# A change to a kernel

A Trainium2 kernel in Tile. Each change is traced through the code before it is run; then its result is given, and at the end why.

## The inputs

From the reference program:

~~~python
D_MODEL = 1024
BATCH = 1
SEQ = 2048
DEPTH = 1
GRID_W = 64
MIX_WIDTH = 2 * D_MODEL
HG_WIDTH = MIX_WIDTH // 2
HG_HEAD_DIM = 128
HG_HEADS = HG_WIDTH // HG_HEAD_DIM
HG_CHUNK = 32
NA_WIDTH = MIX_WIDTH - HG_WIDTH
NA_HEAD_DIM = 64
NA_HEADS = NA_WIDTH // NA_HEAD_DIM
NA_ROWS_MAX = 8
NA_KC = 16
NA_SPAN = 2 * NA_KC
IN_COLS = 5 * HG_WIDTH + 4 * NA_WIDTH
ADA_COLS = 3 * D_MODEL
DEEPNORM_ALPHA = (2 * DEPTH) ** 0.25
DEEPNORM_BETA = (8 * DEPTH) ** -0.25
LN_EPS = 1e-5
RMS_EPS = 1e-6
kernel_name = "hymba_hgrn2_natten_deepnorm_encoder"
_drawn_inputs = setup_inputs
def setup_inputs(seed: int = 0) -> dict:
    key = jax.random.key(seed)
    ks = jax.random.split(key, 12)
    f32 = jnp.float32
    x = jax.random.normal(ks[0], (BATCH, SEQ, D_MODEL), f32)
    c = jax.random.normal(ks[1], (BATCH, D_MODEL), f32)
    ada_w = jax.random.normal(ks[2], (DEPTH, D_MODEL, ADA_COLS), f32) * D_MODEL ** -0.5
    ada_b = jax.random.normal(ks[3], (DEPTH, ADA_COLS), f32) * 0.02
    w_in = jax.random.normal(ks[4], (DEPTH, D_MODEL, IN_COLS), f32) * D_MODEL ** -0.5
    lb_logits = jax.random.normal(ks[5], (2, DEPTH, HG_WIDTH), f32)
    hg_norm_g = 1.0 + 0.02 * jax.random.normal(ks[6], (DEPTH, HG_HEAD_DIM), f32)
    rpb = jax.random.normal(ks[7], (DEPTH, NA_HEADS, 2 * NA_ROWS_MAX - 1, 2 * NA_KC - 1), f32) * 0.1
    w_out = jax.random.normal(ks[8], (DEPTH, MIX_WIDTH, D_MODEL), f32) * (MIX_WIDTH ** -0.5 * DEEPNORM_BETA)
    ln_g = 1.0 + 0.02 * jax.random.normal(ks[9], (DEPTH, D_MODEL), f32)
    ln_b = 0.02 * jax.random.normal(ks[10], (DEPTH, D_MODEL), f32)
    return {"x": x, "c": c, "ada_w": ada_w, "ada_b": ada_b, "w_in": w_in, "lb_logits": lb_logits,
            "hg_norm_g": hg_norm_g, "rpb": rpb, "w_out": w_out, "ln_g": ln_g, "ln_b": ln_b}
def setup_inputs(seed=0):
    import zlib
    import numpy as np
    out = dict(_drawn_inputs(seed))
    spreads = {}
    factors = {'ada_b': 4.584, 'hg_norm_g': 68.912, 'rpb': 62.222, 'ln_g': 22.032, 'ln_b': 23.242}
    for name, (base, spread) in spreads.items():
        noise = np.random.default_rng([zlib.crc32(name.encode()), seed]).standard_normal(out[name].shape)
        drawn = base * np.exp(spread * noise) if base else spread * noise
        out[name] = __import__('jax').numpy.asarray(drawn.astype(out[name].dtype))
    for name, factor in factors.items():
        out[name] = (out[name] * factor).astype(out[name].dtype)
    return out
~~~

## The kernel

This version passes the check below. Parts that the changes do not touch are left out, as marked.

~~~python
import math
from contextlib import ExitStack, contextmanager
import concourse.bass as bass
import concourse.tile as tile
from concourse import mybir
from concourse.masks import make_identity
from concourse._compat import with_exitstack
F32 = mybir.dt.float32
F32R = mybir.dt.float32r
U32 = mybir.dt.uint32
AF = mybir.ActivationFunctionType
ALU = mybir.AluOpType
PSUM = bass.MemoryType.PSUM
D = 1024
SEQ = 2048
P = 128
KT = D // P
HALF = 1024
GRP = 512
NHEAD = 8
NPAIR = 8
GW = 64
BIG = -1.0e30
ECAP = 1.0e18
ALPHA = 2.0 ** 0.25
LN_EPS = 1e-5
PRI = 1500
RMS_EPS = 1e-6
KS = (0, 8, 24, 32)
@with_exitstack
def body(ctx: ExitStack, tc: tile.TileContext, t):
    nc = tc.nc
    dve, act, pool, pe = nc.vector, nc.scalar, nc.gpsimd, nc.tensor
    dma = nc.sync.dma_start
    x, out = t["x"], t["out"]
    cp = ctx.enter_context(tc.tile_pool(name="cp", bufs=1))
    pp = ctx.enter_context(tc.tile_pool(name="pp", bufs=2, space=PSUM))
# ... lines 38 to 49 stand in the diff
            return t[name]
# ... lines 51 to 57 stand in the diff
    sg_d = [dram(f"sgd{i}", (P, HALF)) for i in range(NHEAD)]
    nq_d = [dram(f"nq{i}", (P, 512)) for i in range(NPAIR)]
# ... lines 60 to 67 stand in the diff
        cnt[0] += 1
        f = sys._getframe(1)
        while f.f_code.co_name in ("ps", "short", "tl", "ot", "evac", "back"):
# ... lines 71 to 76 stand in the diff
    def ps(tag="mx"):
# ... lines 78 to 84 stand in the diff
    make_identity(nc, ident)
    ones = cp.tile([P, P], F32, name="ones")
    pool.memset(ones, 1.0)
    mska = cp.tile([P, P], F32, name="mska")
    dma(mska, t["mska"])
    mskd = cp.tile([P, 2, 32], F32, name="mskd")
    dma(mskd, t["mskd"])
    msks = cp.tile([P, 32], F32, name="msks")
    dma(msks, t["msks"])
    pdb = [cp.tile([P, 2 * P], F32, name=f"pdb{i}") for i in range(2)]
    for b in pdb:
        pool.memset(b, 0.0)
    pd_i = [0]
    eps_ln = cp.tile([P, 1], F32, name="eps_ln")
# ... lines 99 to 148 stand in the diff
        dve.tensor_scalar(v, var, scale, epst, op0=ALU.mult, op1=ALU.add)
        l = cp.tile([P, n], F32, tag="rs_l", name=nm("l"), bufs=4)
        act.activation(l, v, AF.Ln)
        act.activation(dst, l, AF.Exp, scale=-0.5)
        dve.tensor_mul(l, dst, dst)
        dve.tensor_mul(l, l, v)
        dve.tensor_scalar(l, l, -0.5, 1.5, op0=ALU.mult, op1=ALU.add)
        dve.tensor_mul(dst, dst, l)
    def ln_tile(src, dst):
        st = cp.tile([P, 2, 6], F32, tag="bnst", name=nm("bnst"), bufs=4)
        for i in range(2):
            dve.bn_stats(st[:, i, :], src[i])
        mv = cp.tile([P, 2], F32, tag="bnmv", name=nm("bnmv"), bufs=4)
        dve.bn_aggr(mv, st)
        r = cp.tile([P, 1], F32, tag="bnr", name=nm("bnr"), bufs=4)
        rstd_of(r, mv[:, 1:2], LN_EPS, 1.0)
        for i in range(2):
            dve.tensor_scalar(dst[i], src[i], mv[:, 0:1], r, op0=ALU.subtract, op1=ALU.mult)
    def xhat_tiles(g):
        xs = []
        for i in range(4):
            xt = [tl("x"), tl("x")]
            r0 = g * GRP + i * P
            for a in range(2):
                dma(xt[a], x[r0:r0 + P, a * 512:(a + 1) * 512])
            ln_tile(xt, xt)
# ... lines 175 to 181 stand in the diff
        act.activation(tmp, pt, AF.Identity, scale=scale1[:, k:k + 1], bias=shift[:, k:k + 1])
        dve.tensor_copy(hi, tmp)
        e_lo.tensor_tensor(lo, tmp, hi, op=ALU.subtract)
    hts = {}
    def h_alloc():
        for g in range(2):
# ... lines 188 to 219 stand in the diff
    l1m = cp.tile([P, 16], F32, name="l1m")
# ... lines 221 to 233 stand in the diff
    dma(normg, t["hg_norm_g"])
    sfb = [cp.tile([P, P], F32, name=f"sfb{u}") for u in range(NHEAD)]
    def sigmoid(e):
        dve.tensor_scalar_min(e, e, ECAP)
        act.activation(e, e, AF.Ln, bias=1.0)
        act.activation(e, e, AF.Exp, scale=-1.0)
    def rms_out(u, g, o_sb, sg, tok):
        sq = tl("t")
        act.activation(sq, o_sb, AF.Square)
        pss = ps("ss")
        pe.matmul(pss, ones, sq, start=True, stop=True)
        r = tl("t")
        act.activation(r, pss, AF.Ln, scale=1.0 / 128.0, bias=eps_rms)
        act.activation(r, r, AF.Exp, scale=-0.5)
        dve.tensor_mul(r, r, o_sb)
        yv = tl("t")
        pool.tensor_tensor(yv, r, sg, op=ALU.mult)
        dma(yT[u][:, tok:tok + 512], yv)
    def v4(tl, b):
        return tl.rearrange("p (n c) -> p n c", c=b)
    def hgrn_proj(u, half):
        st = {"e": {}, "q": [], "vt": [], "sg": []}
        for d, c0 in ((0, 2048), (1, 3072)):
            pz = proj((c0 + u * P) // P)
            with tc.high_priority(offset=PRI):
                for g in range(2):
                    e = tl("e")
                    act.activation(e, pz[g], AF.Exp, scale=-1.0)
                    st["e"][d, g] = e
        pq = proj(u)
        with tc.high_priority(offset=PRI):
            for g in range(2):
                q = tl("q")
                dve.tensor_copy(q, pq[g])
                st["q"].append(q)
        pi = proj((1024 + u * P) // P)
        with tc.high_priority(offset=PRI):
            for g in range(2):
                v = tl("vt")
                act.activation(v, pi[g], AF.Copy)
                st["vt"].append(v)
        pg = proj((4096 + u * P) // P)
        for g in range(2):
            with tc.high_priority(offset=PRI):
                gt = tl("gt")
                act.activation(gt, pg[g], AF.Copy, scale=normg[:, 0:1])
                r = tl("gt")
                act.activation(r, pg[g], AF.Exp, scale=-1.0)
            sigmoid(r)
            sg = tl("sg")
            pool.tensor_tensor(sg, gt, r, op=ALU.mult)
            st["sg"].append(sg)
        return st
    def hgrn(u, half, st):
        zs, qs, vts, sgs = st["e"], st["q"], st["vt"], st["sg"]
        S = {}
        if half == 1:
            S[0, 0] = sfb[u]
        ubs, decs, qibs, os_, vs = {}, {}, {}, {}, {}
        decb_all = tl("decb", shape=[P, 8])
        for g in range(2):
            q, vt = qs[g], vts[g]
            pv = ps("tr")
            for b in range(4):
                pe.transpose(pv[:, b * P:(b + 1) * P], vt[:, b * P:(b + 1) * P], ident)
            v = tl("v")
            act.activation(v, pv, AF.Copy)
            cs, ks = {}, {}
            for d in range(2):
                col = d * 8 + u
                e = zs[d, g]
                dve.tensor_scalar_min(e, e, ECAP)
                L = tl("g")
                act.activation(L, e, AF.Ln, bias=1.0)
# ... lines 308 to 313 left out
                for b in range(4):
                    lo, hi = b * P, (b + 1) * P
# ... lines 316 to 322 left out
            for d in range(2):
                c, k = cs[d], ks[d]
                last = 127 if d == 0 else 0
                ei = tl("ei")
                act.activation(ei, c, AF.Exp)
                dec = tl("dec", shape=[P, 4])
# ... lines 329 to 335 left out
                de = tl("de")
# ... lines 337 to 339 left out
                pk = ps("tr")
                for b in range(4):
                    pe.transpose(pk[:, b * P:(b + 1) * P], de[:, b * P:(b + 1) * P], ident)
                ke = tl("ke")
# ... lines 344 to 359 left out
                else:
                    if g == 0:
                        ub = tl("ub")
# ... lines 363 to 368 left out
            for d in range(2):
                c, k = cs[d], ks[d]
                mid = 7 if d == 0 else 8
                d0 = tl("d0")
# ... lines 373 to 378 left out
                for b in range(4):
                    for j in range(4):
                        o0 = b * P + j * 32
                        dst = pb[j * 32:(j + 1) * 32, d * P + b * 32:d * P + (b + 1) * 32]
                        pe.matmul(dst, d0[:, o0:o0 + 32], eq[:, o0:o0 + 32], start=True, stop=True, skip_group_check=True, tile_position=(0, j * 32))
            for w in (16, 32, 64):
# ... lines 385 to 397 left out
                act.activation(xq, xq, AF.Exp)
# ... lines 399 to 401 left out
                for b in range(4):
                    m = max(w, 32)
                    for j in range(P // m):
                        s0 = j * m
                        t0 = s0 if w == 16 else (j ^ 1) * m
                        pe.matmul(pa[s0:s0 + m, b * P + t0:b * P + t0 + m], xk[:, b * P + s0:b * P + s0 + m],
                                  xq[:, b * P + t0:b * P + t0 + m], start=True, stop=True, skip_group_check=True, tile_position=(0, s0))
            pm = tl("pm")
            dve.copy_predicated(v4(pm, P), mska.rearrange("p (o c) -> p o c", o=1).to_broadcast([P, 4, P]).bitcast(U32), v4(pa, P))
            pd = pdb[pd_i[0] % 2]
            pd_i[0] += 1
            for d in range(2):
                dve.copy_predicated(v4(pd[:, d * P:(d + 1) * P], 32), mskd[:, d:d + 1, :].to_broadcast([P, 4, 32]).bitcast(U32), v4(pb[:, d * P:(d + 1) * P], 32))
            ps_ = tl("pd", shape=[P, P])
            dve.tensor_tensor(ps_, pd[:, 0:P], pd[:, P:2 * P], op=ALU.add)
            for j in range(4):
                sl = slice(j * 32, (j + 1) * 32)
                dve.copy_predicated(v4(pm, P)[sl, :, sl], msks[sl].rearrange("p (o c) -> p o c", o=1).to_broadcast([32, 4, 32]).bitcast(U32), v4(ps_, 32)[sl])
            po = ps("po")
            for b in range(4):
# ... lines 422 to 425 left out
                pe.matmul(po[:, sl], v[:, sl], pm[:, sl], start=(b == 0), stop=not (has_f or has_b), skip_group_check=True)
                if has_f:
                    pe.matmul(po[:, sl], S[0, bb], qibs[0, g][:, sl], start=False, stop=not has_b, skip_group_check=True)
            os_[g] = po
        R = None
        if half == 0:
            ds_ = tl("dsuf", shape=[P, 8])
# ... lines 433 to 435 left out
        for g in (1, 0):
            po = os_[g]
            for b in range(3, -1, -1):
                sl = slice(b * P, (b + 1) * P)
                if R is not None:
                    pe.matmul(po[:, sl], R, qibs[1, g][:, sl], start=False, stop=True, skip_group_check=True)
                if half == 0 and g == 0 and b == 0:
                    break
                rn = tl("Sb", shape=[P, P])
                if R is None:
                    dve.tensor_copy(rn, ubs[g][:, sl])
                else:
                    dve.scalar_tensor_tensor(rn, R, decs[1, g][:, b:b + 1], ubs[g][:, sl], op0=ALU.mult, op1=ALU.add)
                R = rn
            ob = tl("t")
            act.activation(ob, po, AF.Copy)
            tk = slice(g * 512, (g + 1) * 512)
            if half == 0:
# ... lines 454 to 456 left out
                for b in range(4):
                    sl = slice(b * P, (b + 1) * P)
                    pool.tensor_scalar(qb[:, sl], qibs[1, g][:, sl], ds_[:, g * 4 + b:g * 4 + b + 1], 1.0, op0=ALU.mult, op1=ALU.mult)
# ... lines 460 to 462 left out
        if half == 1:
            for g in range(2):
                tk = slice(g * 512, (g + 1) * 512)
                qb, o1, sg = tl("cl"), tl("cl"), tl("cl")
                dma(qb, qb_d[u][:, tk])
                dma(o1, op_d[u][:, tk])
                dma(sg, sg_d[u][:, tk])
                po = ps("pc")
# ... lines 471 to 511 stand in the diff
        return bass.AP(tab.tensor, base.offset, [[64, nq], [nrow * 64, 16], [1, n * 64]])
    def load_bias(p, j, kind):
        bt = tl("bias", shape=[P, 15, 2, 32])
        bf = bt.rearrange("p a h k -> p (a h k)")
        jt = JT[j]
        if kind == "mid":
            dma(bf, table_ap(tint[p], 22, jt, 8, 0, 15))
        elif kind == "top":
            dma(bf[0:64, 0:11 * 64], table_ap(tint[p], 22, jt, 4, 4, 11))
            dma(bf[64:128, 0:8 * 64], table_ap(tedge[p], 15, jt, 4, 4, 8))
            pool.memset(bf[64:128, 8 * 64:11 * 64], BIG)
        else:
            pool.memset(bf[0:64, 0:4 * 64], BIG)
            dma(bf[0:64, 4 * 64:12 * 64], table_ap(tedge[p], 15, jt, 4, 0, 8))
            dma(bf[64:128, 0:12 * 64], table_ap(tint[p], 22, jt, 4, 4, 12))
        return bt
    pbuf, pb_i = [], [0]
    def natten_init(n):
        pbuf.clear()
        for i in range(n):
# ... lines 532 to 564 stand in the diff
            av = a.rearrange("p (j r c) -> p j r c", j=4, c=16)
            bv = b.rearrange("p (j r c) -> p j r c", j=4, c=16)
            dve.tensor_copy(av[0:64], rv[0:64])
            dve.tensor_copy(bv[64:128], rv[64:128])
# ... lines 569 to 582 stand in the diff
        def put_k(raw, n, off):
            o, i = slice(off, off + n), slice(0, n)
            dve.tensor_copy(KA[0:64, o], raw[0:64, i])
            dve.tensor_copy(KB[64:128, o], raw[64:128, i])
            act.activation(KA[64:128, o], KA[0:64, o], AF.Copy)
# ... lines 588 to 612 stand in the diff
                ws.append(w)
            for c in range(nr // 4):
                pv = ps("pt")
                for j in range(4):
# ... lines 617 to 638 stand in the diff
        (KA, KB, KL), QS, V, sgs = st["K"], st["Q"], st["V"], st["sg"]
        po = {}
        def tiles(R, j, bt):
            k0, nr = ((0, 11), (4, 15), (12, 15), (20, 12))[R]
            nk = nr * 32
            nch = (nk + P - 1) // P
            pts = []
            for hh in range(2):
                Q, K = (QS[R][hh], (KA, KB)[hh])
                qv = Q[:, j * P:(j + 1) * P]
                kr = (k0 - r_base)
                kv = K.rearrange("p (r c) -> p r c", c=GW)[:, kr:kr + nr, KS[j]:KS[j] + 32]
                lv = KL.rearrange("p (r c) -> p r c", c=GW)[:, kr:kr + nr, KS[j]:KS[j] + 32]
                hs_ = slice(hh * 64, hh * 64 + 64)
                sc = ps("sc")
                pe.matmul(sc[:, 0:nk], qv, kv, start=True, stop=False)
                pe.matmul(sc[:, 0:nk], qv[hs_], lv[hs_], start=False, stop=True)
                s = pbuf[pb_i[0] % len(pbuf)]
                pb_i[0] += 1
                mx = cp.tile([P, 3], F32, tag="mx", name=nm("mx"), bufs=6)
                dve.tensor_tensor_reduce(s[:, 0:nk].rearrange("p (r c) -> p r c", c=32), sc[:, 0:nk].rearrange("p (r c) -> p r c", c=32),
                                         bt[:, 0:nr, hh, :], scale=-0.125, scalar=3.0e38, op0=ALU.add, op1=ALU.min, accum_out=mx[:, 0:1])
                act.activation(s[:, 0:nk], s[:, 0:nk], AF.Exp, scale=-1.0, bias=mx[:, 0:1], accum_out=mx[:, 1:2])
                dve.reciprocal(mx[:, 2:3], mx[:, 1:2])
                pool.tensor_scalar(s[:, 0:nk], s[:, 0:nk], mx[:, 2:3], 1.0, op0=ALU.mult, op1=ALU.mult)
                ptp = ps("pt")
                for c in range(nch):
                    pe.transpose(ptp[:, c * P:(c + 1) * P], s[:, c * P:(c + 1) * P], ident)
                pt = tl("pt")
                if hh == 0:
                    dve.tensor_copy(pt[:, 0:nch * P], ptp[:, 0:nch * P])
                else:
                    act.activation(pt[:, 0:nch * P], ptp[:, 0:nch * P], AF.Copy)
                pts.append(pt)
            c0 = (k0 - r_base) // 4
            for c in range(nch):
                for hh in range(2):
                    hs_ = slice(hh * 64, hh * 64 + 64)
                    pe.matmul(po[R][hs_, j * P:(j + 1) * P], V[c0 + c][:, j * P + hh * 64:j * P + hh * 64 + 64], pts[hh][:, c * P:(c + 1) * P],
                              start=(c == 0), stop=(c == nch - 1), skip_group_check=True, tile_position=(0, hh * 64))
        def finish(R):
            yv = tl("yv")
            y4 = yv.rearrange("p (r j c) -> p j r c", j=4, c=16)
            o4 = po[R].rearrange("p (j r c) -> p j r c", j=4, c=16)[:, :, ::-1, :]
            s4 = sgs[R].rearrange("p (r j c) -> p j r c", j=4, c=16)
            for j in range(4):
                dve.tensor_tensor(y4[:, j], o4[:, j], s4[:, j], op=ALU.mult)
            dma(yT[8 + p][:, R * 512:(R + 1) * 512], yv)
        if half == 0:
            po[0] = ps("po")
# ... lines 689 to 691 left out
        else:
            po[1], po[2] = ps("po"), ps("po")
            for j in range(4):
                bt = load_bias(p, j, "mid")
                tiles(1, j, bt)
                tiles(2, j, bt)
            finish(1)
            finish(2)
            po[3] = ps("po")
# ... lines 701 to 731 stand in the diff
            for k in range(KT):
                a, b = short(F32R), short(F32R)
# ... lines 734 to 757 stand in the diff
        for ki, k in enumerate(KORD):
            for n in range(2):
                hi, lo = tl(f"wh{ki}_{n}", F32R), tl(f"wl{ki}_{n}", F32R)
                raw = ot("wraw", 3)
                dma(raw, t["w_out"][k * P:(k + 1) * P, n * 512:(n + 1) * 512])
                act.activation(hi, raw, AF.Copy)
                (pool if n else dve).tensor_tensor(lo, raw, hi, op=ALU.subtract)
                wo[k, n] = (hi, lo)
# ... lines 766 to 772 stand in the diff
        pzs, xts = {}, {}
# ... lines 774 to 780 stand in the diff
                q4 = KORD[qi_ * 4] // 4
                dma(yr.rearrange("p (a b) -> p a b", b=P), yq[q4][:, :, tk])
                yh, yl = ot("yh", 4, F32R), ot("yl", 4, F32R)
                act.activation(yh, yr, AF.Copy)
                pool.tensor_tensor(yl, yr, yh, op=ALU.subtract)
                for i in range(4):
                    kk = slice(i * P, (i + 1) * P)
                    f, l = (qi_ == 0 and i == 0), (qi_ == 3 and i == 3)
                    for n in range(2):
                        wh, wl = wo[q4 * 4 + i, n]
                        pe.matmul(pz[n], yh[:, kk], wh, start=f, stop=False)
                        pe.matmul(pz[n], yh[:, kk], wl, start=False, stop=False)
                        pe.matmul(pz[n], yl[:, kk], wh, start=False, stop=l)
        def out_fin(tt):
            tk = slice(tt * P, (tt + 1) * P)
            pz = pzs[tt]
# ... lines 797 to 799 left out
            for n in range(2):
                tmp = ot("tmp", 2)
                dve.tensor_tensor(tmp, pz[n], gt[n], op=ALU.mult)
                dve.scalar_tensor_tensor(xt[n], xt[n], ALPHA, tmp, op0=ALU.mult, op1=ALU.add)
            ln_tile(xt, xt)
            for n in range(2):
                pool.tensor_tensor(xt[n], xt[n], lng[n], op=ALU.mult)
                pool.tensor_tensor(xt[n], xt[n], lnb[n], op=ALU.add)
                dma(out[tk, n * 512:(n + 1) * 512], xt[n])
        for tt in range(3):
            out_part(tt, 0, 2)
        for tt in range(3):
            out_part(tt, 2, 4)
            out_fin(tt)
        for tt in range(3, 16):
            out_part(tt, 0, 4)
            out_fin(tt)
def _arrays(inp):
    import numpy as np
# ... lines 819 to 828 stand in the diff
    a["rpb"] = f["rpb"].reshape(2, 120, 31)
    a["w_out"] = f["w_out"].reshape(2 * D, D)
    a["ln_g"] = f["ln_g"].reshape(1, D)
    a["ln_b"] = f["ln_b"].reshape(1, D)
    s = np.arange(P)
    i, j = s[:, None], s[None, :]
    a["mska"] = (i // 16 != j // 16).astype(np.float32)
    i, j = s[:, None] % 32, np.arange(32)[None, :]
# ... lines 837 to 839 left out
    return {k: np.ascontiguousarray(v) for k, v in a.items()}
def kernel(**inputs):
# ... lines 842 to 845 left out
    for name, a in _arrays(inputs).items():
        arrays[f"in_{name}"] = a
        t[name] = nc.dram_tensor(f"in_{name}", a.shape, mybir.dt.from_np(a.dtype), kind="ExternalInput").ap()
    t["out"] = nc.dram_tensor("out_0", (SEQ, D), F32, kind="ExternalOutput").ap()
# ... lines 850 to 852 left out
    return r.results[0]["out_0"].reshape(1, SEQ, D)
~~~

## The check

Each version is built for the chip and then run in the instruction-level simulator with its race detector on. The run must end, and the outputs must be finite and agree with the reference within bounds. A version can fail by a data race, a semaphore race, a deadlock, NaN or inf, wrong values, a read of memory that it has not written, or a refusal by the build. The simulator fills memory that was never written with NaN and refuses most reads of bytes that still belong to an earlier tile. Tile gives a tile its slot at its first write; tiles of one tag take their slots in the order in which the code first writes them, while other ready work may be reordered; a deadlock over slots is found when the kernel is built.

## Change 1, to the kernel above

~~~diff
--- before.py
+++ after.py
@@ -38,12 +38,17 @@
     main = ctx.enter_context(ExitStack())
     hp = main.enter_context(tc.tile_pool(name="hp", bufs=1))
     wp = main.enter_context(tc.tile_pool(name="wp", bufs=2))
+    sh = main.enter_context(tc.tile_pool(name="sh", bufs=2))
     cur = {}
     @contextmanager
-    def phase(name, bufs, psb={"mx": 6}, pmap={}):
-        with tc.tile_pool(name=name, bufs=1, reuse_waits="tile") as p, \
-                tc.tile_pool(name="p" + name, bufs=1, space=PSUM, reuse_waits="tile") as q:
-            cur.update(pool=p, bufs=bufs, psum=q, ps=psb, map=pmap, lo=pool if name[0] == "h" else dve)
+    def psum_phase(name, psb, pmap={}):
+        with tc.tile_pool(name="p" + name, bufs=1, space=PSUM, reuse_waits="tile") as q:
+            cur.update(psum=q, ps=psb, map=pmap)
+            yield
+    @contextmanager
+    def phase(name, bufs, smap={}):
+        with tc.tile_pool(name=name, bufs=1, reuse_waits="tile") as p:
+            cur.update(pool=p, bufs=bufs, smap=smap, lo=pool if name[0] == "h" else dve)
             yield
     def dram(name, shape, dt=F32):
         if name in t:
@@ -51,7 +56,7 @@
         return nc.dram_tensor(name, shape, dt, kind="Internal").ap()
     yq = [dram(f"yq{i}", (P, 4, SEQ)) for i in range(4)]
     yT = [yq[i // 4][:, i % 4, :] for i in range(16)]
-    gate_d = dram("gate_d", (P, D))
+    gate_d = dram("gate_d", (8, P))
     hs = [dram(f"hs{k}", (P, 2, HALF)) for k in range(KT)]
     op_d = [dram(f"op{i}", (P, HALF)) for i in range(NHEAD)]
     qb_d = [dram(f"qb{i}", (P, HALF)) for i in range(NHEAD)]
@@ -60,8 +65,8 @@
     nk_d = [dram(f"nk{i}", (P, 768)) for i in range(NPAIR)]
     nv_d = [dram(f"nv{i}", (P, 768)) for i in range(NPAIR)]
     ng_d = [dram(f"ng{i}", (P, 512)) for i in range(NPAIR)]
-    tedge = [dram(f"tedge{i}", (3, 16, 15, 2, 32)) for i in range(NPAIR)]
-    tint = [dram(f"tint{i}", (3, 16, 22, 2, 32)) for i in range(NPAIR)]
+    tedge = dram("tedge", (NPAIR, 3, 16, 15, 2, 32))
+    tint = dram("tint", (NPAIR, 3, 16, 22, 2, 32))
     cnt = [0]
     def nm(s):
         import sys
@@ -71,6 +76,9 @@
             f = f.f_back
         return f"{s}_{f.f_code.co_name}{f.f_lineno}_{cnt[0]}"
     def tl(tag, dt=F32, shape=None):
+        if tag in cur["smap"]:
+            tag = cur["smap"][tag]
+            return sh.tile([P, 512], dt, tag=tag, name=nm(tag), bufs=SH[tag])
         return cur["pool"].tile([P, 512] if shape is None else shape, dt, tag=tag, name=nm(tag), bufs=cur["bufs"].get(tag, 1))
     def short(dt=F32):
         return tl("s", dt)
@@ -78,7 +86,6 @@
         if tag == "pj":
             return pp.tile([P, 512], F32, tag=tag, name=nm("pj"))
         tag = cur["map"].get(tag, tag)
-        tag = tag if tag in cur["ps"] else "mx"
         return cur["psum"].tile([P, 512], F32, tag=tag, name=nm("ps"), bufs=cur["ps"][tag])
     act.preload_act_table_set("natural_log_exp_and_others")
     ident = cp.tile([P, P], F32, name="ident")
@@ -99,50 +106,29 @@
     pool.memset(eps_ln, LN_EPS)
     eps_rms = cp.tile([P, 1], F32, name="eps_rms")
     pool.memset(eps_rms, RMS_EPS)
-    c_sb = cp.tile([P, KT], F32, name="c_sb")
-    dma(c_sb, t["c"])
     adab = cp.tile([P, 24], F32, name="adab")
     dma(adab, t["ada_b"])
-    cact = cp.tile([P, KT], F32, name="cact")
-    ctmp = cp.tile([P, KT], F32, name="ctmp")
-    act.activation(ctmp, c_sb, AF.Exp, scale=-1.0)
-    dve.tensor_scalar_min(ctmp, ctmp, ECAP)
-    act.activation(ctmp, ctmp, AF.Ln, bias=1.0)
-    act.activation(ctmp, ctmp, AF.Exp, scale=-1.0)
-    dve.tensor_mul(cact, c_sb, ctmp)
     shift = cp.tile([P, KT], F32, name="shift")
     scale1 = cp.tile([P, KT], F32, name="scale1")
-    def ada_tile(j):
-        ws = []
-        for i in range(2):
-            w = tl("ada")
-            dma(w, t["ada_w"][j][:, i * 512:(i + 1) * 512])
-            ws.append(w)
-        return lambda k: ws[k // 4][:, (k % 4) * P:(k % 4 + 1) * P]
-    def modcol(m):
-        pm = ps()
-        for i, j in ((0, m), (1, 8 + m)):
-            w = ada_tile(j)
-            for k in range(KT):
-                pe.matmul(pm[:, i:i + 1], w(k), cact[:, k:k + 1], start=(k == 0), stop=(k == KT - 1))
-        dve.tensor_tensor(shift[:, m:m + 1], pm[:, 0:1], adab[:, m:m + 1], op=ALU.add)
-        dve.scalar_tensor_tensor(scale1[:, m:m + 1], pm[:, 1:2], 1.0, adab[:, 8 + m:9 + m], op0=ALU.add, op1=ALU.add)
+    gatec = cp.tile([P, KT], F32, name="gatec")
+    mod = {}
+    def mod_init():
+        c = mod["c"] = tl("cb", shape=[P, D])
+        dma(c, t["c"].to_broadcast([P, D]))
+        r = tl("ada", shape=[P, D])
+        act.activation(r, c, AF.Exp, scale=-1.0)
+        sigmoid(r)
+        dve.tensor_mul(c, c, r)
+    def modcol(j, dst, plus):
+        w = tl("ada", shape=[P, D])
+        dma(w, t["ada_w"][j])
+        s = cp.tile([P, 1], F32, tag="mods", name=nm("mods"), bufs=4)
+        dve.tensor_tensor_reduce(w, w, mod["c"], scale=1.0, scalar=0.0, op0=ALU.mult, op1=ALU.add, accum_out=s)
+        dve.scalar_tensor_tensor(dst, s, plus, adab[:, j:j + 1], op0=ALU.add, op1=ALU.add)
     def modgate():
-        gts = [short(), short()]
-        cbs = [short(), short()]
-        for i in range(2):
-            dma(gts[i], t["ada_bg"][:, i * 512:(i + 1) * 512].to_broadcast([P, 512]))
-        for k in range(KT):
-            dve.tensor_scalar_mul(cbs[k // 4][:, (k % 4) * P:(k % 4 + 1) * P], ones, cact[:, k:k + 1])
         for m in range(8):
-            w = ada_tile(16 + m)
-            pm = ps()
-            for k in range(KT):
-                pe.matmul(pm[:, 0:P], cbs[k // 4][:, (k % 4) * P:(k % 4 + 1) * P], w(k), start=(k == 0), stop=(k == KT - 1))
-            gs = gts[m // 4][:, (m % 4) * P:(m % 4 + 1) * P]
-            dve.tensor_tensor(gs, pm[:, 0:P], gs, op=ALU.add)
-        for i in range(2):
-            dma(gate_d[:, i * 512:(i + 1) * 512], gts[i])
+            modcol(16 + m, gatec[:, m:m + 1], 0.0)
+        dma(gate_d.rearrange("m p -> p m"), gatec)
     def rstd_of(dst, var, epst, scale, newton=True):
         n = dst.shape[1]
         v = cp.tile([P, n], F32, tag="rs_v", name=nm("v"), bufs=4)
@@ -175,7 +161,7 @@
             xs.append(xt)
         return xs
     def h_piece(xs, k, hi, lo, e_lo):
-        pt = ps()
+        pt = ps("pt")
         for i in range(4):
             pe.transpose(pt[:, i * P:(i + 1) * P], xs[i][k // 4][:, (k % 4) * P:(k % 4 + 1) * P], ident)
         tmp = short()
@@ -188,32 +174,35 @@
             for k in range(KT):
                 for s in range(2):
                     hts[g, k, s] = hp.tile([P, GRP], F32R, tag=f"h{g}_{k}_{s}", name=nm("h"))
-    def load_split(src, nb, dst_hi=None, dst_lo=None, e_lo=None):
+    def load_split(src, nb, alloc=None, pri=PRI):
         his, los = [], []
-        with tc.high_priority(offset=PRI):
+        with tc.high_priority(offset=pri):
             for i in range(nb):
                 raw = wp.tile([P, 512], F32, tag="wraw", name=nm("wr"))
                 dma(raw, src(i))
-                hi = wp.tile([P, 512], F32R, tag="whi", name=nm("wh"), bufs=3)
-                lo = wp.tile([P, 512], F32R, tag="wlo", name=nm("wl"), bufs=3)
+                if alloc:
+                    hi, lo = alloc("wh"), alloc("wl")
+                else:
+                    hi = wp.tile([P, 512], F32R, tag="whi", name=nm("wh"), bufs=3)
+                    lo = wp.tile([P, 512], F32R, tag="wlo", name=nm("wl"), bufs=3)
                 act.activation(hi, raw, AF.Copy)
                 cur["lo"].tensor_tensor(lo, raw, hi, op=ALU.subtract)
                 his.append(hi)
                 los.append(lo)
         return his, los
+    def proj_mm(pz, his, los, g, k):
+        wh = his[k // 4][:, (k % 4) * P:(k % 4 + 1) * P]
+        wl = los[k // 4][:, (k % 4) * P:(k % 4 + 1) * P]
+        for n, (a, b) in enumerate(((wh, hts[g, k, 0]), (wh, hts[g, k, 1]), (wl, hts[g, k, 0]))):
+            pe.matmul(pz, a, b, start=(k == 0 and n == 0), stop=(k == KT - 1 and n == 2))
     def proj(ct):
         wv = t["w_in"][ct]
         his, los = load_split(lambda i: wv[:, i * 512:(i + 1) * 512], 2)
         outs = []
         for g in range(2):
             pz = ps("pj")
-            n = 0
             for k in range(KT):
-                wh = his[k // 4][:, (k % 4) * P:(k % 4 + 1) * P]
-                wl = los[k // 4][:, (k % 4) * P:(k % 4 + 1) * P]
-                for a, b in ((wh, hts[g, k, 0]), (wh, hts[g, k, 1]), (wl, hts[g, k, 0])):
-                    pe.matmul(pz, a, b, start=(n == 0), stop=(n == 3 * KT - 1))
-                    n += 1
+                proj_mm(pz, his, los, g, k)
             outs.append(pz)
         return outs
     lbt = cp.tile([P, 16], F32, name="lbt")
@@ -221,13 +210,11 @@
     def lower_bounds():
         lg = cp.tile([P, 16], F32, name="lbl")
         dma(lg, t["lb_logits"])
-        pr = cp.tile([P, 16], F32, name="lbp")
-        dve.tensor_tensor(pr, lg, lg, op=ALU.subtract)
-        act.activation(pr, pr, AF.Exp)
-        rc = cp.tile([P, 16], F32, name="lbr")
-        dve.reciprocal(rc, pr)
-        dve.tensor_mul(pr, pr, rc)
-        dve.tensor_tensor(lbt, pr, pr, op=ALU.subtract)
+        dve.tensor_tensor(lbt, lg, lg, op=ALU.subtract)
+        act.activation(lbt, lbt, AF.Exp)
+        dve.reciprocal(lg, lbt)
+        dve.tensor_mul(lbt, lbt, lg)
+        dve.tensor_tensor(lbt, lbt, lbt, op=ALU.subtract)
         dve.tensor_scalar(l1m, lbt, -1.0, 1.0, op0=ALU.mult, op1=ALU.add)
         act.activation(l1m, l1m, AF.Ln)
     normg = cp.tile([P, 1], F32, name="normg")
@@ -471,41 +458,35 @@
                 pe.matmul(po, R, qb, start=True, stop=True)
                 dve.tensor_tensor(o1, po, o1, op=ALU.add)
                 rms_out(u, g, o1, sg, g * 512)
-    def bias_tables():
-        bigt = short()[:, 0:352]
+    def bias_fill():
+        bigt = tl("s")[:, 0:448]
         pool.memset(bigt, BIG)
-        for p in range(NPAIR):
-            flat = tint[p].rearrange("a q r h k -> (a q) (r h k)").rearrange("a (x y) -> (a x) y", y=352)
-            dma(flat[0:128, :], bigt)
-            dma(flat[128:192, :], bigt[0:64, :])
-        for hg in range(2):
-            rp = cp.tile([120, 31], F32, tag="rp", name=nm("rp"), bufs=2)
-            dma(rp, t["rpb"][hg])
-            nbs = []
-            for j in range(3):
-                nbt = short()
-                pool.memset(nbt, BIG)
-                nbs.append(nbt[0:120])
-            def put(j, i0, i1, kc0, dk, s0, ds):
-                n = i1 - i0
-                nbt = nbs[j]
-                o = i0 * 32 + kc0
-                dst = bass.AP(nbt.tensor, nbt[:, o:o + 1].offset, [list(nbt.ap[0]), [32 + dk, n], [1, 16]])
-                src = bass.AP(rp.tensor, rp[:, s0:s0 + 1].offset, [list(rp.ap[0]), [ds, n], [1, 16]])
-                dve.tensor_scalar(dst, src, 8.0, None, op0=ALU.mult)
-            put(0, 0, 9, 0, 0, 15, -1)
-            put(0, 9, 16, 1, 1, 7, 0)
-            put(1, 0, 16, 0, 1, 7, 0)
-            put(2, 0, 8, 8, 1, 7, 0)
-            put(2, 8, 16, 16, 0, 7, -1)
-            for h8 in range(8):
-                h = hg * 8 + h8
-                p, hh = h // 2, h % 2
-                for j in range(3):
-                    src = nbs[j][h8 * 15:(h8 + 1) * 15].rearrange("p (q k) -> p q k", k=32)
-                    dma(tedge[p][j].rearrange("q r h k -> r q h k")[:, :, hh, :], src)
-                    src = nbs[j][h8 * 15 + 3:h8 * 15 + 11].rearrange("p (q k) -> p q k", k=32)
-                    dma(tint[p][j].rearrange("q r h k -> r q h k")[7:15, :, hh, :], src)
+        rows = tint.rearrange("a j q r h k -> (a j q) (r h k)").rearrange("(x y) m -> y x m", y=P)
+        src = bigt.rearrange("p (o m) -> p o m", o=1).to_broadcast([P, 3, 448])
+        dma(rows[:, :, 0:448], src)
+        dma(rows[:, :, 960:1408], src)
+    def bias_tables(hg):
+        rp = cp.tile([120, 31], F32, tag="rp", name=nm("rp"))
+        dma(rp, t["rpb"][hg])
+        nbt = tl("nb", shape=[P, 1536])
+        pool.memset(nbt, BIG)
+        def put(j, i0, i1, kc0, dk, s0, ds):
+            n = i1 - i0
+            o = j * 512 + i0 * 32 + kc0
+            dst = bass.AP(nbt.tensor, nbt[:, o:o + 1].offset, [[nbt.ap[0][0], 120], [32 + dk, n], [1, 16]])
+            src = bass.AP(rp.tensor, rp[:, s0:s0 + 1].offset, [list(rp.ap[0]), [ds, n], [1, 16]])
+            dve.tensor_scalar(dst, src, 8.0, None, op0=ALU.mult)
+        put(0, 0, 9, 0, 0, 15, -1)
+        put(0, 9, 16, 1, 1, 7, 0)
+        put(1, 0, 16, 0, 1, 7, 0)
+        put(2, 0, 8, 8, 1, 7, 0)
+        put(2, 8, 16, 16, 0, 7, -1)
+        for h8 in range(8):
+            p, hh = (hg * 8 + h8) // 2, h8 % 2
+            src = nbt[h8 * 15 + 3:h8 * 15 + 11].rearrange("p (q k) -> p q k", k=32)
+            dma(tint[p].rearrange("j q r h k -> r (j q) h k")[7:15, :, hh, :], src)
+            src = nbt[h8 * 15:(h8 + 1) * 15].rearrange("p (q k) -> p q k", k=32)
+            dma(tedge[p].rearrange("j q r h k -> r (j q) h k")[:, :, hh, :], src)
     JT = (0, 1, 1, 2)
     def table_ap(tab, nrow, jt, nq, row0, n):
         base = tab[jt, 0, row0, 0, 0:1]
@@ -532,33 +513,26 @@
             b = tl("pbuf")
             pool.memset(b[:, 352:512], 0.0)
             pbuf.append(b)
-    def natten_proj(p, half):
-        r_base = 4 if half else 0
+    NCOL = (("q", 5120), ("k", 6144), ("v", 7168), ("g", 8192))
+    def evac(pt):
+        raw = tl("raw")
+        with tc.high_priority(offset=PRI):
+            act.activation(raw, pt, AF.Copy)
+        return raw
+    def natten_mm(p):
+        return {n: [evac(z) for z in proj((c + p * P) // P)] for n, c in NCOL}
+    def natten_post(p, half, raws):
         st = {"Q": {}, "V": {}, "sg": {}}
-        def evac(pt):
-            raw = tl("raw")
-            with tc.high_priority(offset=PRI):
-                act.activation(raw, pt, AF.Copy)
-            return raw
         def back(src, n0, n1):
-            raw = tl("raw")
+            raw = tl("bk")
             dma(raw[:, 0:n1 - n0], src[:, n0:n1])
             return raw
-        def gate_of(raw):
-            r = tl("raw")
-            act.activation(r, raw, AF.Exp, scale=-1.0)
-            sigmoid(r)
+        def gate_of(raw, R):
             sg = tl("sg")
-            pool.tensor_tensor(sg, raw, r, op=ALU.mult)
-            return sg
-        pg = proj((8192 + p * P) // P)
-        if half == 0:
-            st["sg"][0] = gate_of(evac(pg[0]))
-            dma(ng_d[p], evac(pg[1]))
-        else:
-            st["sg"][1] = gate_of(back(ng_d[p], 0, 512))
-            st["sg"][2] = gate_of(evac(pg[0]))
-            st["sg"][3] = gate_of(evac(pg[1]))
+            act.activation(sg, raw, AF.Exp, scale=-1.0)
+            sigmoid(sg)
+            pool.tensor_tensor(sg, raw, sg, op=ALU.mult)
+            st["sg"][R] = sg
         def put_q(raw, R):
             a, b = tl("Q", F32R), tl("Q", F32R)
             rv = raw.rearrange("p (r j c) -> p j r c", j=4, c=16)[:, :, ::-1, :]
@@ -569,14 +543,14 @@
             dve.tensor_tensor(av[64:128], rv[0:64], av[0:64], op=ALU.subtract)
             dve.tensor_tensor(bv[0:64], rv[64:128], bv[64:128], op=ALU.subtract)
             st["Q"][R] = (a, b)
-        pq = proj((5120 + p * P) // P)
+        r0, r1 = raws["q"]
         if half == 0:
-            put_q(evac(pq[0]), 0)
-            dma(nq_d[p], evac(pq[1]))
+            put_q(r0, 0)
+            dma(nq_d[p], r1)
         else:
             put_q(back(nq_d[p], 0, 512), 1)
-            put_q(evac(pq[0]), 2)
-            put_q(evac(pq[1]), 3)
+            put_q(r0, 2)
+            put_q(r1, 3)
         nt = (28 if half else 12) * GW
         KA, KB, KL = (tl(n, F32R, [P, nt]) for n in ("KA", "KB", "KL"))
         st["K"] = (KA, KB, KL)
@@ -588,25 +562,23 @@
             act.activation(KB[0:64, o], KB[64:128, o], AF.Copy)
             pool.tensor_tensor(KL[0:64, o], raw[0:64, i], KA[0:64, o], op=ALU.subtract)
             pool.tensor_tensor(KL[64:128, o], raw[64:128, i], KB[64:128, o], op=ALU.subtract)
-        pk = proj((6144 + p * P) // P)
+        r0, r1 = raws["k"]
         if half == 0:
-            r0 = evac(pk[0])
             put_k(r0, 512, 0)
             dma(nk_d[p][:, 0:256], r0[:, 256:512])
-            r1 = evac(pk[1])
             put_k(r1, 256, 512)
             dma(nk_d[p][:, 256:768], r1)
         else:
             put_k(back(nk_d[p], 0, 512), 512, 0)
             put_k(back(nk_d[p], 512, 768), 256, 512)
-            put_k(evac(pk[0]), 512, 768)
-            put_k(evac(pk[1]), 512, 1280)
+            put_k(r0, 512, 768)
+            put_k(r1, 512, 1280)
         def put_v(raw, n, chunk):
             nr = n // GW
             rv = raw[:, 0:n].rearrange("p (r c) -> p r c", c=GW)
             ws = []
             for ks_, st_ in ((0, 32), (8, 16)):
-                w = tl("vw")
+                w = tl("vw1" if ks_ else "vw0")
                 wv = w.rearrange("p (w r c) -> p w r c", w=2, c=32)[:, :, 0:nr, :]
                 src = bass.AP(rv.tensor, rv[:, 0, ks_:ks_ + 1].offset, [list(rv.ap[0]), [st_, 2], [GW, nr], [1, 32]])
                 (dve if ks_ else pool).tensor_scalar(wv, src, 1.0, 1.0, op0=ALU.mult, op1=ALU.mult)
@@ -617,22 +589,28 @@
                     w, i = ((ws[0], 0), (ws[1], 0), (ws[1], 1), (ws[0], 1))[j]
                     o = i * 256 + c * P
                     pe.transpose(pv[:, j * P:(j + 1) * P], w[:, o:o + P], ident)
-                vt = tl("V")
+                vt = tl("V2" if chunk + c > 4 else "V")
                 act.activation(vt, pv, AF.Copy)
                 st["V"][chunk + c] = vt
-        pv_ = proj((7168 + p * P) // P)
+        r0, r1 = raws["v"]
         if half == 0:
-            r0 = evac(pv_[0])
             put_v(r0, 512, 0)
             dma(nv_d[p][:, 0:256], r0[:, 256:512])
-            r1 = evac(pv_[1])
             put_v(r1, 256, 2)
             dma(nv_d[p][:, 256:768], r1)
         else:
             put_v(back(nv_d[p], 0, 512), 512, 0)
             put_v(back(nv_d[p], 512, 768), 256, 2)
-            put_v(evac(pv_[0]), 512, 3)
-            put_v(evac(pv_[1]), 512, 5)
+            put_v(r0, 512, 3)
+            put_v(r1, 512, 5)
+        r0, r1 = raws["g"]
+        if half == 0:
+            gate_of(r0, 0)
+            dma(ng_d[p], r1)
+        else:
+            gate_of(back(ng_d[p], 0, 512), 1)
+            gate_of(r0, 2)
+            gate_of(r1, 3)
         return st
     def natten(p, half, st):
         r_base = 4 if half else 0
@@ -701,31 +679,47 @@
             for j in range(4):
                 tiles(3, j, load_bias(p, j, "bot"))
             finish(3)
-    def run_units(pj, mix, half, hook=None):
-        st = pj(0, half)
-        for u in range(8):
-            nxt = None
-            mix(u, half, st)
-            if hook:
-                hook(u)
-            if u < 7:
-                nxt = pj(u + 1, half)
-            st = nxt
+    SH = {"e": 8, "q": 4, "vt": 2, "gt": 2, "sg": 4}
     HPS = ({"tr": 1, "pu": 1, "pa": 1, "pb": 1, "po": 2}, {"ss": "po", "pc": "po"})
-    NB = {"raw": 6, "sg": 6, "Q": 6, "V": 10, "vw": 3, "bias": 3, "pbuf": 6, "pt": 4, "yv": 1}
-    HB = {"e": 8, "q": 4, "vt": 2, "gt": 2, "sg": 4, "c": 4, "qi0": 1, "qi1": 3, "v": 2, "pm": 1, "ub": 1, "Sf": 6, "Sb": 5, "pd": 1, "dec": 4, "decb": 1, "dsuf": 1, "g": 4, "ei": 1, "de": 2, "ke": 1, "d0": 4, "x": 4, "t": 3, "cl": 3}
-    with phase("st", {"ada": 16, "x": 16, "s": 6}):
-        for m in range(8):
-            modcol(m)
-        h_alloc()
-        for g in range(2):
-            xs = xhat_tiles(g)
+    NPS = {"sc": 2, "pt": 2, "po": 2}
+    HB = {"c": 4, "qi0": 1, "qi1": 3, "v": 2, "pm": 1, "ub": 1, "Sf": 6, "Sb": 5, "pd": 1, "dec": 4, "decb": 1, "dsuf": 1, "g": 4, "ei": 1, "de": 2, "ke": 1, "d0": 4, "x": 4, "t": 3, "cl": 3}
+    SB_ = {"cb": 1, "ada": 6, "x": 16, "w3": 4}
+    NB0 = {"V": 5, "pbuf": 5, "pt": 4, "yv": 1, "bias": 3, "x": 6, "s": 4, "nb": 1}
+    NB1 = {"V": 6, "pbuf": 6, "pt": 4, "yv": 1, "bias": 3, "Q": 6}
+    SMS = {"raw": "e", "s": "sg", "w1": "q", "w2": "vt", "w2l": "gt"}
+    SM0 = {"raw": "e", "Q": "q", "sg": "sg", "vw0": "vt", "vw1": "gt", "e": "e", "q": "q", "vt": "vt", "gt": "gt"}
+    SMH = {"e": "e", "q": "q", "vt": "vt", "gt": "gt", "sg": "sg", "raw": "e"}
+    SM1 = {"raw": "e", "sg": "sg", "vw0": "vt", "vw1": "vt", "bk": "gt", "V2": "q"}
+    def startup():
+        mod_init()
+        xs = {0: xhat_tiles(0)}
+        ws = []
+        for i, (n, c) in enumerate(NCOL):
+            if i == 2:
+                xs[1] = xhat_tiles(1)
+            wv = t["w_in"][c // P]
+            ws.append(load_split(lambda a: wv[:, a * 512:(a + 1) * 512], 2, (lambda a: tl("w2l" if i == 2 and a == "wl" else f"w{i}", F32R)) if i else None, 0))
+        acc = {(0, 0): ps("pj"), (1, 0): ps("pj"), (2, 0): ps("sc"), (3, 0): ps("sc"), (0, 1): ps("po"), (1, 1): ps("po")}
+        for k in range(KT):
+            modcol(k, shift[:, k:k + 1], 0.0)
+            modcol(8 + k, scale1[:, k:k + 1], 1.0)
+            for g in range(2):
+                h_piece(xs[g], k, hts[g, k, 0], hts[g, k, 1], pool)
+            for (i, g), pz in acc.items():
+                proj_mm(pz, *ws[i], g, k)
+        raws = {n: [None, None] for n, _ in NCOL}
+        for i, g in ((0, 0), (1, 0), (0, 1), (1, 1), (2, 0), (3, 0)):
+            raws[NCOL[i][0]][g] = evac(acc[i, g])
+        for i in (2, 3):
+            pz = ps("pj")
             for k in range(KT):
-                h_piece(xs, k, hts[g, k, 0], hts[g, k, 1], pool if k % 2 else dve)
-        lower_bounds()
+                proj_mm(pz, *ws[i], 1, k)
+            raws[NCOL[i][0]][1] = evac(pz)
+        modgate()
+        return raws
     def n0_hook(u):
-        if u == 1:
-            modgate()
+        if u == 0:
+            bias_tables(1)
         if u in (2, 4):
             g = (u - 2) // 2
             xs = xhat_tiles(2 + g)
@@ -734,24 +728,41 @@
                 h_piece(xs, k, a, b, pool)
                 dma(hs[k][:, 0, g * GRP:(g + 1) * GRP], a.bitcast(F32))
                 dma(hs[k][:, 1, g * GRP:(g + 1) * GRP], b.bitcast(F32))
-    with phase("n0", {**NB, "x": 8, "ada": 4, "Q": 4, "V": 5, "s": 5, "pbuf": 5, "sg": 3, "raw": 6, "vw": 3}):
-        bias_tables()
-        natten_init(5)
-        run_units(natten_proj, natten, 0, n0_hook)
-    with phase("h0", HB, *HPS):
-        run_units(hgrn_proj, hgrn, 0)
+    def mixers(pj, mix, half, st, nxt, hook=None):
+        for u in range(8):
+            mix(u, half, st)
+            if hook:
+                hook(u)
+            st = pj(u + 1, half) if u < 7 else nxt()
+        return st
+    def natten_proj(p, half):
+        return natten_post(p, half, natten_mm(p))
+    h_alloc()
+    with psum_phase("n0", NPS):
+        with phase("st", SB_, SMS):
+            raws = startup()
+            lower_bounds()
+        with phase("n0", NB0, SM0):
+            bias_fill()
+            bias_tables(0)
+            natten_init(5)
+            st = mixers(natten_proj, natten, 0, natten_post(0, 0, raws), lambda: hgrn_proj(0, 0), n0_hook)
+    def half1():
         h_alloc()
         for g in range(2):
             for k in range(KT):
                 for s in range(2):
                     dma(hts[g, k, s].bitcast(F32), hs[k][:, s, g * GRP:(g + 1) * GRP])
-        run_units(hgrn_proj, hgrn, 1)
-    with phase("n1", NB, {"sc": 2, "pt": 2, "po": 2}):
+        return hgrn_proj(0, 1)
+    with psum_phase("h", *HPS), phase("h", HB, SMH):
+        st = mixers(hgrn_proj, hgrn, 0, st, half1)
+        raws = mixers(hgrn_proj, hgrn, 1, st, lambda: natten_mm(0))
+    with psum_phase("n1", NPS), phase("n1", NB1, SM1):
         natten_init(6)
-        run_units(natten_proj, natten, 1)
+        mixers(natten_proj, natten, 1, natten_post(0, 1, raws), lambda: None)
     main.close()
     KORD = [0, 1, 2, 3, 4, 5, 6, 7, 8, 9, 10, 11, 12, 13, 14, 15]
-    with phase("wo", {}) as _, tc.tile_pool(name="op", bufs=1, reuse_waits="tile") as op:
+    with psum_phase("wo", {"mx": 6}), phase("wo", {}), tc.tile_pool(name="op", bufs=1, reuse_waits="tile") as op:
         wo = {}
         def ot(tag, bufs, dt=F32):
             return op.tile([P, 512], dt, tag=tag, name=nm(tag), bufs=bufs)
@@ -766,7 +777,7 @@
         lng, lnb, gt = [], [], []
         for i in range(2):
             cs_ = slice(i * 512, (i + 1) * 512)
-            for lst, src in ((lng, t["ln_g"][:, cs_].to_broadcast([P, 512])), (lnb, t["ln_b"][:, cs_].to_broadcast([P, 512])), (gt, gate_d[:, cs_])):
+            for lst, src in ((lng, t["ln_g"][:, cs_].to_broadcast([P, 512])), (lnb, t["ln_b"][:, cs_].to_broadcast([P, 512])), (gt, gate_d.rearrange("m p -> (m p)").rearrange("(o n) -> o n", o=1)[:, cs_].to_broadcast([P, 512]))):
                 a = ot("lnc", 6)
                 dma(a, src)
                 lst.append(a)
@@ -774,7 +785,7 @@
         def out_part(tt, q0, q1):
             tk = slice(tt * P, (tt + 1) * P)
             if q0 == 0:
-                pzs[tt] = [ps(), ps()]
+                pzs[tt] = [ps("mx"), ps("mx")]
             pz = pzs[tt]
             for qi_ in range(q0, q1):
                 yr = ot("yr", 3)
@@ -819,10 +830,9 @@
     f = {k: np.asarray(v) for k, v in inp.items()}
     a = {}
     a["x"] = f["x"].reshape(SEQ, D)
-    a["c"] = f["c"].reshape(KT, P).T
-    a["ada_w"] = f["ada_w"].reshape(KT, P, 24, P).transpose(2, 1, 0, 3).reshape(24, P, D)
+    a["c"] = f["c"].reshape(1, D)
+    a["ada_w"] = f["ada_w"].reshape(D, 24, P).transpose(1, 2, 0)
     a["ada_b"] = f["ada_b"].reshape(24, P).T
-    a["ada_bg"] = f["ada_b"].reshape(1, 3 * D)[:, 2 * D:]
     a["w_in"] = f["w_in"].reshape(KT, P, 72, P).transpose(2, 1, 0, 3).reshape(72, P, D)
     a["lb_logits"] = f["lb_logits"].reshape(16, P).T
     a["hg_norm_g"] = f["hg_norm_g"].reshape(P, 1)
~~~

### Trace

**Step 1, the diff in order.**
- Pools: new `sh` (SBUF, sizes from `SH`); `phase` is split into `psum_phase` and `phase`, which gains `smap`.
- DRAM: `gate_d` becomes (8,128); `tedge` and `tint` become one tensor each with leading dim 8.
- `tl` sends mapped tags to `sh`; `ps` loses its fallback to `mx`.
- Modulation: the matmul form becomes `tensor_tensor_reduce` against a broadcast `c`; new `gatec`, `mods`.
- `h_piece` uses PSUM tag `pt`; `load_split` gains `alloc`; `proj_mm` is factored out; `lower_bounds` reuses tiles.
- `bias_fill` writes only the outer rows of `tint`; `bias_tables(hg)` writes rows 7:15 and `tedge`.
- natten: projections and post-processing are separated; tags `bk`, `vw0`, `vw1`, `V2` are new.
- Drivers: `startup`, `mixers`, and new buffer tables `SB_`, `NB0`, `NB1`, `SM*`.
- Output stage: `gate_d` is read by broadcast, and `ps("mx")` is explicit. Host: layouts of `c` and `ada_w`.

**Step 2, modulation values.** Host `ada_w` is `reshape(D, 24, P).transpose(1, 2, 0)`, so tile j holds w[p,d] = ada_w[d, 128j+p]. `c` is (1,1024), broadcast to 128 rows, and `c * r` gives silu after `sigmoid(r)`. The reduce multiplies, then adds from 0.0, and `mods` [P,1] gets the dot product. `plus` is 0.0 for shift, 1.0 for scale and 0.0 for gate, with `adab[:, j:j+1]` for j = 0..7, 8..15, 16..23. For m=7, p=127, `gate_d` flat index is 1023, the column that the output stage reads. This closes on `dma(gate_d.rearrange("m p -> p m"), gatec)`.

**Step 3, bias tables.** A `tint` row group has 22*64 = 1408 elements. `rows[:, :, 0:448]` covers rows 0..6, `960:1408` covers rows 15..21, and the eight head rows land in `[7:15]`, 7*64 = 448 to 15*64 = 960. The row count is 8*3*16 = 384 = 3*128, matching the `[P, 3, 448]` source. No byte is left unwritten once both `hg` calls have run. `bias_tables(1)` runs in the hook at u=0, before pair 4 (heads 8 and 9) is loaded. `tint[p]` carries its offset through `base.offset` into `table_ap`. Closed.

**Step 4, PSUM.** `pp` has 2 banks and `NPS` 2+2+2, so 8. In `startup` `acc` takes pj 2, sc 2, po 2, and `h_piece` cycles pt 2. Each accumulation group has its own bank, so one `start` cannot clear another's written bits, since the Trainium skill's PSUM page confines the clear to the output's 2 KiB bank. The later `ps("pj")` calls follow the evacuations of the earlier ones. `hgrn_proj` inside n0 and `natten_mm` inside h use only `pj`. Closed.

**Step 5, startup slots.** i=0 weights take `whi`/`wlo`, 2 of 3 each. i=1 takes four `w1` tiles in `q` (4). i=2 takes `vt` 2 and `gt` 2. i=3 takes `w3` 4. The lambda reads `i` within its own iteration. `raw` maps to `e`: six evacuations plus two is 8 of 8. `x` is 16: `xhat_tiles(0)` and `xhat_tiles(1)` keep 8 each live. It fits exactly.

**Step 6, SBUF in n1 (largest phase), bytes.** hp 32*2048 = 65536; sh 20*2048 = 40960; wp 8*2048 = 16384. n1: V 6, pbuf 6, pt 4, yv 1, Q 6 = 23*2048 = 47104; bias 3*3840 = 11520; KA, KB, KL 3*7168 = 21504; together 80128. The `cp` tiles: ident, ones, mska, mskd, msks 1920; pdb 2048; sfb 4096; small tiles at 32-byte rounding about 1696; together 9760. The total is 212768 against about 208 KiB. It fits by a narrow margin, with some doubt over constants.

**Step 7, the x tag in n0.** `NB0` has `"x": 6`; before it was 8. `SM0` has no key `x`, so `tl("x")` goes to the phase pool with 6 slots. Who holds them? `xhat_tiles` runs `xt = [tl("x"), tl("x")]` for i = 0..3, which is 8 tiles, each first written by a DMA. The hook at u=2 calls `xs = xhat_tiles(2 + g)`, then for each k calls `h_piece(xs, k, a, b, pool)`.
- Slots 0..5 go to xs[0][0], xs[0][1], xs[1][0], xs[1][1], xs[2][0], xs[2][1].
- xs[3][0] is seventh. Its first write needs a release, the earliest candidate being xs[0][0].
- `h_piece` at k reads `xs[i][k // 4]` for i = 0..3. xs[0][0] is read for k = 0, 1, 2, 3, so its release waits for the k=3 transpose. xs[1][0] and xs[2][0] are the same, and the [1] tiles wait for k=7.

**Step 8, can reordering rescue it?** Could the k=3, i=0 transpose run before k=0, i=3? Each k writes a new PSUM tile from `pt = ps("pt")`, and `NPS` gives `pt` 2 slots. k=0 and k=1 may start their i=0..2 transposes. k=2 needs the k=0 bank released, which needs `act.activation(tmp, pt, ...)`, which reads the whole tile and thus needs the i=3 transpose from xs[3][0]. So k=3 is never reached. The cycle is: xs[3][0] DMA → release of xs[0][0] → transpose at k=3 → pt slot → k=0 activation → transpose of xs[3][0] → xs[3][0] DMA. No other `x` user in n0 adds slots. Every schedule meets it.

**Step 9, is anything live missed?** Could ln_tile copy away from these slots? No: `ln_tile(xt, xt)` works in place, and the same tiles are appended to `xs`. The cycle stands.

**Step 10, the s tag beside it.** Per k the first writes are tmp, a, b with 4 slots; the next tmp takes the fourth and the next a takes the slot of the old tmp, free after `lo`. No cycle there.

**Step 11, weighing.** Values, tables and banks trace clean. The space total is tight but within the limit. The slot cycle on `x` in the n0 hook is certain: 8 tiles must coexist in 6 slots. It should be found when the kernel is built, as a deadlock over slots. The SBUF total near the limit is the lesser possibility.

Verdict before the run: it deadlocks (chance of passing: 4 in 100).

### Result

The version deadlocked.

~~~text
DeadlockException: Deadlock detected!
Tile x_xhat_tiles156_484_2183 (needed by I-2185, InstDMACopy from kernel.py::159) is waiting for a slot of tag 'x' of pool 'n0' (bufs=6); all of that tag's slots are held by x_xhat_tiles156_463_2120, x_xhat_tiles156_464_2121, x_xhat_tiles156_470_2141, x_xhat_tiles156_471_2142, x_xhat_tiles156_477_2162, x_xhat_tiles156_478_2163.
Tile ps_h_piece164_501_2232 (needed by I-2233, InstMatmult from kernel.py::166) is waiting for a slot of tag 'pt' of pool 'pn0' (bufs=2); all of that tag's slots are held by ps_h_piece164_493_2206, ps_h_piece164_497_2219.
Tile bias_load_bias495_683_3158 (needed by I-3161, InstMemset from kernel.py::503) is waiting for a slot of tag 'bias' of pool 'n0' (bufs=3); all of that tag's slots are held by bias_load_bias495_598_2711, bias_load_bias495_607_2749, bias_load_bias495_674_3120.
Tile ps_tiles631_612_2767 (needed by I-2768, InstMatmult from kernel.py::632) is waiting for a slot of tag 'sc' of pool 'pn0' (bufs=2); all of that tag's slots are held by ps_tiles631_603_2729, ps_tiles631_608_2753.
Tile KB_<genexpr>555_660_3065 (needed by I-3068, InstTensorCopy from kernel.py::560) is waiting for a slot of tag 'KB' of pool 'n0' (bufs=1); all of that tag's slots are held by KB_<genexpr>555_566_2580.
Tile KL_<genexpr>555_661_3066 (needed by I-3071, InstTensorTensor from kernel.py::563) is waiting for a slot of tag 'KL' of pool 'n0' (bufs=1); all of that tag's slots are held by KL_<genexpr>555_567_2581.
Tile vt_put_v581_662_3081 (needed by I-3082, InstTensorScalarPtr from kernel.py::584) is waiting for a slot of tag 'vt' of pool 'sh' (bufs=2); all of that tag's slots are held by vt_put_v581_568_2596, vt_put_v581_574_2615.
Tile gt_put_v581_663_3083 (needed by I-3084, InstTensorScalarPtr from kernel.py::584) is waiting for a slot of tag 'gt' of pool 'sh' (bufs=2); all of that tag's slots are held by gt_put_v581_569_2598, gt_put_v581_575_2617.
[cut]
~~~

## Trying a fix

Steps 7 and 8 found this. The message's `x` wait, with its six holders, is xs[3][0] short of a slot; its `pt` wait, with two holders, is k=2. `NB0` must hold 8 `x` tiles, and one `s` slot goes to pay for half of the added space.

~~~diff
--- before.py
+++ after.py
@@ -685,5 +685,5 @@
     HB = {"c": 4, "qi0": 1, "qi1": 3, "v": 2, "pm": 1, "ub": 1, "Sf": 6, "Sb": 5, "pd": 1, "dec": 4, "decb": 1, "dsuf": 1, "g": 4, "ei": 1, "de": 2, "ke": 1, "d0": 4, "x": 4, "t": 3, "cl": 3}
     SB_ = {"cb": 1, "ada": 6, "x": 16, "w3": 4}
-    NB0 = {"V": 5, "pbuf": 5, "pt": 4, "yv": 1, "bias": 3, "x": 6, "s": 4, "nb": 1}
+    NB0 = {"V": 5, "pbuf": 5, "pt": 4, "yv": 1, "bias": 3, "x": 8, "s": 3, "nb": 1}
     NB1 = {"V": 6, "pbuf": 6, "pt": 4, "yv": 1, "bias": 3, "Q": 6}
     SMS = {"raw": "e", "s": "sg", "w1": "q", "w2": "vt", "w2l": "gt"}
~~~

Eight `x` slots hold all of `xhat_tiles`, so the first transposes can finish. At most `tmp`, `a` and `b` are live under `s`, so three slots suffice. By step 6's count n0 becomes 78080 + 4096 - 2048 = 80128 bytes, equal to n1; keeping four `s` slots would exceed the limit. The narrow margin remains the main risk, followed by a shared-tag or numerical fault that the deadlock hid. Chance of passing: 80 in 100.

The patched version passed the check.

The run confirms that eight `x` slots end the cycle, that three `s` slots are enough, and that phase `n0` fits. The patched version was not run on a chip. The patch cures the fault for the check and leaves the pool split, shared pool and u=0 table build intact. It gives up one `s` slot: the next `tmp` now takes the old `tmp` slot and waits for its release.

## Why change 1 failed

The rule is that a tag needs as many slots as it has tiles that must live together before the first of them can be released. It follows from a tile taking its slot at its first write and keeping it until its last use. Before the change, `"x": 8` matched the eight tiles that `xhat_tiles` hands to `h_piece`, so the eight tiles of one call could live together, and none of them had to wait for the release of another of the same call.

On a chip. The build stops while the instructions are being ordered, so no program exists and nothing reaches a chip.

The trace in hindsight. The forecast was right, and by the real cause, which steps 7 and 8 decided. The trace named no second fault, and the pass shows none behind the deadlock.

The space doubt of steps 6 and 11 is settled by the patched version: its `NB1` is unchanged, so `n1` fits, and `n0` fits with the same count of bytes. The bias tables of step 3 stand in value, with `bias_tables(1)` called in the hook at u=0 as the change has it. Step 10 found no cycle on `s` with four slots; the patched version passes with three, the number live for one k.

To carry over. When a tag's `bufs` is cut, count the tiles of that tag that one helper must keep alive together, and check whether the first release needs another tag, here `pt` with two slots, to advance past work that reads the tile still waiting.
